# Two-layer conditioned transformer: NSA, MLA and FoX attention, gated FFN

A Trainium2 kernel in raw Bass, and a series of changes to it. Each change is traced through the code, then its result is given.

Five engine programs run side by side over one fixed plan. The sync engine streams weight and modulation units through the four `RAW` slots; the scalar and vector engines split each weight into `WHI` and `WLO`, and the tensor engine forms three products per tile into PSUM banks 0 to 3. Banks 4 to 7 serve transposes, attention and the modulation sums that the vector engine accumulates in `ACC`, while several SBUF rooms are overlaid and reused as the layers advance. Ordering between engines is by semaphores: `Signal.tick` records the running count under a key, `loop` reserves a range for a hardware loop, and `at` returns the count recorded for a key. Layer 0 runs the NSA and MLA pairs, layer 1 the FoX pairs, each followed by a residual addition and an FFN.

## The inputs

The reference program's inputs, by name, type and shape:

~~~text
x: float32 [1, 256, 2048]
c: float32 [1, 2048]
positions: int32 [1, 256]
rel_bias: float32 [32, 8]
ada_w: float32 [2, 2048, 12288]
ada_b: float32 [2, 12288]
norm_mix: float32 [2, 2048]
norm_ffn: float32 [2, 2048]
ffn_w1: float32 [2, 2048, 5632]
ffn_w3: float32 [2, 2048, 5632]
ffn_w2: float32 [2, 5632, 2048]
even_w_in: float32 [1, 2048, 3672]
even_w_out: float32 [1, 2048, 2048]
nsa_gate_b: float32 [1, 24]
nsa_cmp_pos_k: float32 [1, 32, 128]
nsa_cmp_w1_k: float32 [1, 4096, 256]
nsa_cmp_w2_k: float32 [1, 256, 128]
nsa_cmp_pos_v: float32 [1, 32, 128]
nsa_cmp_w1_v: float32 [1, 4096, 256]
nsa_cmp_w2_v: float32 [1, 256, 128]
mla_q_norm: float32 [1, 512]
mla_w_uq: float32 [1, 512, 1536]
mla_kv_norm: float32 [1, 512]
mla_w_ukv: float32 [1, 512, 2048]
fox_w_in: float32 [1, 2048, 8208]
fox_w_out: float32 [1, 2048, 2048]
fox_f_b: float32 [1, 16]
fox_q_norm: float32 [1, 128]
fox_k_norm: float32 [1, 128]
final_norm: float32 [2048]
~~~

## The kernel

This version passes the check below. Parts that the changes do not touch are left out, as marked.

~~~python
from contextlib import ExitStack
import numpy as np
import concourse.bass as bass
import concourse.mybir as mybir
F32, F32R, BF16, I32 = mybir.dt.float32, mybir.dt.float32r, mybir.dt.bfloat16, mybir.dt.int32
ALU, ACT, AX = mybir.AluOpType, mybir.ActivationFunctionType, mybir.AxisListType
P, T, D, FF = 128, 256, 2048, 5632
KT = D // P
EPS, NEG = 1e-6, -1e30
RING = 4
SH1, SC1, G1, SH2, SC2, G2 = range(6)
N_CMP, CMP_LEN, CMP_STRIDE = 15, 32, 16
NSA_SCALE, MLA_SCALE, FOX_SCALE = 128 ** -0.5, 192 ** -0.5, 128 ** -0.5
BUCKET_FROM = [1, 2, 3, 4, 5, 6, 7, 8, 9, 10, 11, 12, 13, 14, 15, 16, 23, 32, 46, 64, 91, 128, 182, 256,
               363, 512, 725, 1024, 1449, 2048, 2897]
C_ID, C_UT, C_ONE, C_NEG, C_THR, C_INV, C_CM, C_CN = 0, 128, 256, 384, 512, 513, 545, 575
C_ALL = 605
V_C, V_MIX, V_FFN, V_QN, V_KVN, V_FQ, V_FK, V_PK = 0, 16, 48, 80, 84, 88, 89, 90
V_PV, V_ADA = 122, 154
def constants():
    c = np.zeros((P, C_ALL), np.float32)
    i = np.arange(P)
# ... lines 23 to 26 left out
    c[:, C_THR] = np.tile(np.array([NEG] + BUCKET_FROM, np.float32), 4)
# ... lines 28 to 34 left out
class Unit:
    def __init__(self, kind, s, n, w_before, a_before, src=None, nk=0, cols=0, kt0=0):
        self.kind, self.s, self.n, self.w_before, self.a_before = kind, s, n, w_before, a_before
        self.src, self.nk, self.cols, self.kt0 = src, nk, cols, kt0
class Chunk:
    def __init__(self, name, i, units, buf, before):
        self.name, self.i, self.units, self.buf, self.before = name, i, units, buf, before
        self.w = [u for u in units if u.kind == "w"]
        self.key = (name, i)
class Signal:
    def __init__(self, sem, known):
        self.sem, self.known, self.noted, self.value = sem, known, {}, 0
    def tick(self, ins, key, by=1):
        ins.then_inc(self.sem, by)
        self.value += by
        self.noted[key] = self.value
    def loop(self, key, n):
        self.noted[key] = self.value
        self.value += n
    def at(self, key):
        return self.known[key] if self.known else 1
class Plan:
    def __init__(self):
        self.s = self.w = self.a = 0
        self.last = [None, None]
        self.kinds = []
    def unit(self, kind, **kw):
        u = Unit(kind, self.s, self.w if kind == "w" else self.a, self.w, self.a, **kw)
        self.s += 1
        self.w += kind == "w"
        self.a += kind == "a"
        self.kinds.append(kind)
        return u
    def chunk(self, name, i, weights, ada=0, buf=None):
        units, done = [], 0
        for j, (src, nk, cols, kt0) in enumerate(weights):
            units.append(self.unit("w", src=src, nk=nk, cols=cols, kt0=kt0))
            while done < ada * (j + 1) // len(weights):
                units.append(self.unit("a"))
# ... lines 74 to 78 left out
class Up:
    def __init__(self, plan, layer, part, first, n, ada):
        self.layer, self.first, self.n, self.ada = layer, first, n, ada
        self.key = ("up", layer, part)
        self.na = 4 if ada else 0
        self.s0, self.w0, self.a0, self.before = plan.s, plan.w, plan.a, list(plan.last)
        self.pattern = []
        for j in range(8):
            self.pattern.append(("w", j))
            if ada and j < 4:
                self.pattern.append(("a", j))
        assert self.s0 % RING == 0 and len(self.pattern) % RING == 0 and self.w0 % 2 == 0
        assert plan.kinds[-RING:] == ["w"] * RING
        for _ in range(n):
            for kind, _j in self.pattern:
                plan.unit(kind)
        plan.last = [self.key + ("gate",), self.key + ("up",)]
    def at(self, kind, j):
        return self.pattern.index((kind, j))
class Machine:
    def __init__(self, nc, t, ctx, known):
        self.nc, self.known, self.signals = nc, known, {}
        self.ctx = ctx
        def sb(name, shape, dt=F32):
            return ctx.enter_context(nc.sbuf_tensor(name, shape, dt))
        def overlay(*groups):
            size, made = 0, []
            for group in groups:
                with ExitStack() as one:
                    made.append([one.enter_context(nc.sbuf_tensor(n, s, d)) for n, s, d in group])
                size = max(size, sum(4 * int(np.prod(s[1:])) for _, s, _ in group))
            sb("room_" + groups[0][0][0], [P, size // 4])
            return made
        self.X = sb("X", [P, 2, D])
        self.ACC = sb("ACC", [P, D])
        self.RAW = sb("RAW", [P, RING, 2048])
        self.WHI = sb("WHI", [P, 2, 2048], F32R)
        self.WLO = sb("WLO", [P, 2, 2048], F32R)
        ((self.AHI, self.ALO), (self.O, self.BF, self.BHI, self.BLO, self.W2C, self.HCT, self.KCT, self.VCN),
         (_, self.KN, self.KRT, self.RP)) = overlay(
            [("AHI", [P, KT, T], F32R), ("ALO", [P, KT, T], F32R)],
            [("O", [P, 16, T], F32), ("BF", [P, 32, 30], F32), ("BHI", [P, 32, 30], F32R),
             ("BLO", [P, 32, 30], F32R), ("W2C", [P, 2, 2, P], F32), ("HCT", [P, 2, 30], F32),
             ("KCT", [P, 32], F32), ("VCN", [P, 2, P], F32)],
            [("O_ROOM", [P, 16, T], F32), ("KN", [P, 8, T], F32), ("KRT", [P, T], F32), ("RP", [P, 2, 8, 64], F32)])
        (self.GHI, self.GLO), (self.XT, self.CQH, self.CQL), (self.QN, self.QR), (self.KT_F, self.V_F) = overlay(
            [("GHI", [P, KT, T], F32R), ("GLO", [P, KT, T], F32R)],
            [("XT", [P, 16, T], F32), ("CQH", [P, 8, T], F32R), ("CQL", [P, 8, T], F32R)],
            [("QN", [P, 8, T], F32), ("QR", [P, 8, T], F32)],
            [("KT_F", [P, 16, T], F32), ("V_F", [P, 2, D], F32)])
        (self.BIAS, self.NV), (self.MV,), (self.QT_F,) = overlay(
            [("BIAS", [P, 8, 384], F32), ("NV", [P, 2, 2, 256], F32)],
            [("MV", [P, 2, 8, P], F32)],
            [("QT_F", [P, 16, T], F32)])
        self.GROW = sb("GROW", [P, D])
        self.ST = sb("ST", [P, 2, 512])
        self.S2 = sb("S2", [P, 2, 512])
        self.TF = sb("TF", [P, 4, T])
        self.L = sb("L", [P, 2, 2, 384])
        self.PT = sb("PT", [P, 2, 2, 384])
        self.CON = sb("CON", [P, C_ALL])
        self.IDB = sb("IDB", [P, P], BF16)
        self.NEGB = sb("NEGB", [P, P], BF16)
        self.VC = sb("VC", [P, V_ADA + 192])
        self.COND = sb("COND", [P, KT])
        self.GS = sb("GS", [P, 4, KT])
        self.SHM = sb("SHM", [P, 4, KT])
        self.MD = sb("MD", [P, KT])
        self.GATES = sb("GATES", [P, 2, 24])
        self.GB = sb("GB", [P, 24])
        self.FB = sb("FB", [P, 16])
        self.ANG = sb("ANG", [P, 4, 32])
        (self.KRR, self.KRO, self.COS, self.SIN), (self.Z, self.CUM) = overlay(
            [("KRR", [P, 2, 64], F32), ("KRO", [P, 2, 64], F32), ("COS", [P, 2, 32], F32), ("SIN", [P, 2, 32], F32)],
            [("Z", [P, 4, 2, 16], F32), ("CUM", [P, 2, 16], F32)])
        self.PI = sb("PI", [P, 2], I32)
        self.PF = sb("PF", [P, 2])
        self.SS = sb("SS", [P, 8])
        self.RS = sb("RS", [P, 4, 8])
        self.MX, self.NM, self.SM, self.RC = (sb(n, [P, 2, 4]) for n in ("MX", "NM", "SM", "RC"))
        self.MC = sb("MC", [P, 16])
        self.SC = sb("SC", [P, 3, 16])
        G = self.GROW
        self.POST_I, self.POST = G[:, 0:256].bitcast(I32), G[:, 256:512]
        self.PSG = G[:, 576:640]
        self.RB, self.RBS, self.DL, self.DL2, self.DL3 = (G[:, 640 + 8 * i:648 + 8 * i] for i in range(5))
        self.TBL = G[:, 704:752].bitcast(BF16).rearrange("p (a g h) -> p a g h", a=3, g=4)
        self.VROWS = [self.TF[:, 2 * (i // 2):2 * (i // 2) + 1, P * (i % 2):P * (i % 2) + P].rearrange("p a b -> p (a b)") for i in range(4)]
        self.OH = [s[:].rearrange("p a b -> p (a b)").bitcast(BF16)[:, 0:2048].rearrange("p (i t) -> p i t", t=P)
                   for s in (self.ST, self.S2)]
        self.PS = ctx.enter_context(nc.psum_tensor("PS", [P, 8, 512], F32))
        self.ID, self.UT, self.ONE = (self.CON[:, c:c + P] for c in (C_ID, C_UT, C_ONE))
        self.raw_full = [ctx.enter_context(nc.semaphore(f"raw_full{i}")) for i in range(RING)]
        self.make_plan(t)
    def __getitem__(self, name):
        if name not in self.signals:
            self.signals[name] = Signal(self.ctx.enter_context(self.nc.semaphore(name)),
                                        self.known.get(name) if self.known else None)
        return self.signals[name]
    def acc(self, buf):
        return self.PS[:, 2 * buf:2 * buf + 2, :]
    def tps(self, k):
        return self.PS[:, 4 + 2 * k:6 + 2 * k, :].rearrange("p a (b t) -> p (a b) t", t=T)
    def xb(self, p):
        s = self.TF if p % 2 else self.S2
        return s[:].rearrange("p a b -> p (a b)")[:, 0:768].rearrange("p (h s) -> p h s", h=2)
    def make_plan(self, t):
        plan = self.plan = Plan()
        def rows(w, cols, n, per=4, tiles=KT):
            return [(w[k * P:(k + per) * P, cols:cols + n].rearrange("(k p) n -> p k n", p=P), per, n, k)
                    for k in range(0, tiles, per)]
# ... lines 190 to 249 left out
    def staged_by(self, key):
        return "st_copied" if key[0] in ("cmp", "mla") or key in [("even_in", i) for i in range(5)] else "st_ready"
    def t_freed_by(self, key):
        if key[0] in ("norm",) or key in (("even_in", 5), ("even_in", 6)):
            return ("tf_ready", key)
        if key[0] in ("even_o", "up", "fox_g"):
            return ("lo_split", key)
        return ("t_read", key)
    def w_view(self, tile, u):
        return tile[:, (u.s if tile is self.RAW else u.n) % (RING if tile is self.RAW else 2), 0:u.nk * u.cols]
def flat(tile):
    return tile.rearrange("p a b -> p (a b)")
def sync_program(block, nc, t, out, m):
    @block.sync
    def _(sp):
        kinds = m.plan.kinds
        def load(u):
            if u.s >= RING:
                if kinds[u.s - RING] == "w":
                    sp.wait_ge(m["lo_ready"].sem, u.w_before - sum(k == "w" for k in kinds[u.s - RING + 1:u.s]))
                else:
                    sp.wait_ge(m["ada_used"].sem, u.a_before - sum(k == "a" for k in kinds[u.s - RING + 1:u.s]))
            slot, full = u.s % RING, m.raw_full[u.s % RING]
            if u.kind == "a":
                layer, seg = m.ADA[u.n // KT]
                kt = u.n % KT
                sp.dma_start(m.RAW[:, slot, :], t["ada_w"][layer][P * kt:P * kt + P, D * seg:D * seg + D]).then_inc(full, 16)
                return
            dst = m.w_view(m.RAW, u).rearrange("p (k n) -> p k n", n=u.cols)
            if isinstance(u.src, tuple):
                sp.dma_start(dst[:, :, 0:24], u.src[0]).then_inc(full, 16)
                m[f"kr_full{slot}"].tick(sp.dma_start(dst[:, :, 24:88], u.src[1]), u.kt0, 16)
            else:
                sp.dma_start(dst, u.src).then_inc(full, 16)
        def load_chunks(chunks):
            for c in chunks:
                for u in c.units:
                    load(u)
        def load_up(up):
            w1, w3 = t["ffn_w1"][up.layer], t["ffn_w3"][up.layer]
            layer, seg = m.ADA[up.a0 // KT] if up.ada else (0, 0)
            with sp.Fori(0, up.n) as i:
                for j, (kind, n) in enumerate(up.pattern):
                    if j < RING:
                        sp.wait_ge(m["lo_ready"].sem, i * 8 + (up.w0 - (RING - 1 - j)))
                    else:
                        held, k = up.pattern[j - RING]
                        if held == "w":
                            sp.wait_ge(m["lo_ready"].sem, i * 8 + (up.w0 + k + 1))
                        else:
                            sp.wait_ge(m["ada_used"].sem, i * 4 + (up.a0 + k + 1))
                    slot = j % RING
                    if kind == "a":
                        src = t["ada_w"][layer][bass.ds(i * (4 * P) + P * n, P), D * seg:D * seg + D]
                        sp.dma_start(m.RAW[:, slot, :], src).then_inc(m.raw_full[slot], 16)
                    else:
                        src = (w1 if n < 4 else w3)[512 * (n % 4):512 * (n % 4) + 512, bass.ds(i * 512 + 512 * up.first, 512)]
                        sp.dma_start(m.RAW[:, slot, :].rearrange("p (k n) -> p k n", n=512),
                                     src.rearrange("(k p) n -> p k n", p=P)).then_inc(m.raw_full[slot], 16)
        m["con_full"].tick(sp.dma_start(m.CON[:], t["const_table"][:, :]), 0, 16)
        for at, src in ((V_C, t["c"].rearrange("a (k p) -> (a k) p", p=P)),
                        (V_MIX, t["norm_mix"].rearrange("a (k p) -> (a k) p", p=P)),
                        (V_FFN, t["norm_ffn"].rearrange("a (k p) -> (a k) p", p=P)),
                        (V_QN, t["mla_q_norm"].rearrange("a (k p) -> (a k) p", p=P)),
                        (V_KVN, t["mla_kv_norm"].rearrange("a (k p) -> (a k) p", p=P)),
                        (V_FQ, t["fox_q_norm"]), (V_FK, t["fox_k_norm"]), (V_PK, t["nsa_cmp_pos_k"][0])):
            m["vec_full"].tick(sp.dma_start(m.VROWS[0][at:at + src.shape[0], :], src), "all", 16)
        m["vec_full"].tick(sp.dma_start(m.VROWS[1][0:32, :], t["nsa_cmp_pos_v"][0]), "all", 16)
        for i in range(2):
            m["vec_full"].tick(sp.dma_start(m.VROWS[2 + i][0:96, :], t["ada_b"][i].rearrange("(k p) -> k p", p=P)), "all", 16)
        for u in m.prologue[:RING]:
            load(u)
        pos = t["positions"]
        m["pos_full"].tick(sp.dma_start(m.POST_I, pos[0:1, :].to_broadcast([P, T])), "all", 16)
        m["pos_full"].tick(sp.dma_start(m.PI[:], pos[0].rearrange("(b p) -> p b", p=P), allow_slow_non_contiguous=True), "all", 16)
        for g in range(4):
            m["pos_full"].tick(sp.dma_start(m.RB[32 * g:32 * g + 32, :], t["rel_bias"][:, :]), "all", 16)
        sp.wait_ge(m["zeroed"].sem, m["zeroed"].at("shifted"))
        for g in range(4):
            m["pos_full"].tick(sp.dma_start(m.RBS[32 * g + 1:32 * g + 32, :], t["rel_bias"][0:31, :]), "all", 16)
# ... lines 330 to 335 left out
        load_chunks(m.even_in)
        sp.wait_ge(m["w_used"].sem, m.even_in[-1].w[-1].n + 1)
        for i, n in enumerate(("nsa_cmp_w2_k", "nsa_cmp_w2_v")):
            m["w2c_full"].tick(sp.dma_start(m.W2C[:, i], t[n][0].rearrange("(k p) n -> p k n", p=P)), "all", 16)
# ... lines 340 to 350 left out
        for tb in range(2):
            sp.wait_ge(m["result"].sem, m["result"].at(tb))
            m["stored"].tick(sp.dma_start(out[0, P * tb:P * tb + P, :], m.X[:, tb, :]), "all", 16)
        sp.wait_ge(m["stored"].sem, m["stored"].at("all"))
def gpsimd_program(block, nc, t, out, m):
    @block.gpsimd
    def _(pool):
        m["zeroed"].tick(pool.memset(m.RBS, 0.0), "shifted")
        m["zeroed"].tick(pool.memset(m.TBL, 0.0), "table")
        rows = [t["ada_b"][layer:layer + 1, D * seg:D * seg + D] for layer, seg in ((0, G1), (0, G2), (1, G1), (1, G2))]
        rows.append(t["final_norm"].rearrange("(a n) -> a n", a=1))
        last_use = [("bias_kept", 5), ("y_added", ("out0", 3)), ("y_added", ("down02", 3)), ("y_added", ("out1", 3)),
                    ("y_added", ("down12", 3))]
        for k, row in enumerate(rows):
            name, key = last_use[k]
            pool.wait_ge(m[name].sem, m[name].at(key))
            m["grow_bias"].tick(pool.dma_start(m.GROW[:], row.to_broadcast([P, D])), k, 16)
            pool.wait_ge(m["grow_bias"].sem, m["grow_bias"].at(k))
def scalar_program(block, nc, t, out, m):
    @block.scalar
    def _(act):
        A = nc.scalar.activation
        def wait(name, key):
            act.wait_ge(m[name].sem, m[name].at(key))
        def hi(u):
            act.wait_ge(m.raw_full[u.s % RING], 16 * (u.s // RING + 1))
            if isinstance(u.src, tuple):
                wait(f"kr_full{u.s % RING}", u.kt0)
            if u.n >= 2:
                act.wait_ge(m["w_used"].sem, u.n - 1)
            A(m.w_view(m.WHI, u), m.w_view(m.RAW, u), ACT.Copy).then_inc(m["hi_ready"].sem, 1)
        def prep(c, ks):
            for k in ks:
                if k < len(c.w):
                    hi(c.w[k])
        def chunk_done(c):
            act.wait_ge(m["w_used"].sem, c.w[-1].n + 1)
        def split_hi(key, dst, src):
            m["hi_split"].tick(A(dst, src, ACT.Copy), key)
        def run(chunks, first=lambda c: None, second=lambda c: None):
            for i, c in enumerate(chunks):
                prep(c, (0, 1))
                if i:
                    first(chunks[i - 1])
                prep(c, (2, 3))
                if i:
                    second(chunks[i - 1])
            first(chunks[-1])
            second(chunks[-1])
        def root(key, n):
            wait("rs_in", key)
            m["rs_root"].tick(A(m.RS[:, 1, 0:n], m.RS[:, 0, 0:n], ACT.Sqrt), key)
        def squares(key, src, junk):
            for tb in range(2):
                m["ss_ready"].tick(A(junk(tb), src(tb), ACT.Square, accum_out=m.SS[:, tb:tb + 1]), key)
            root(key, 2)
        def x_squares(key):
            squares(key, lambda tb: m.X[:, tb, :], lambda tb: flat(m.AHI[:, 8 * tb:8 * tb + 8, :]))
        def norm(n, ready):
            wait(*ready)
            x_squares(("norm", n))
            for g in range(4):
                wait("tf_ready", ("norm", n, g))
                split_hi(("norm", n, g), m.AHI[:, 4 * g:4 * g + 4, :], m.TF[:])
        wait("vc_ready", 0)
        m["silu_done"].tick(A(m.COND[:], m.VC[:, V_C:V_C + KT], ACT.Silu), "cond")
        wait("ang_ready", 0)
        m["trig_ready"].tick(A(m.SIN[:], m.ANG[:, 0:2, :], ACT.Sin), 0)
        m["trig_ready"].tick(A(m.COS[:], m.ANG[:, 2:4, :], ACT.Sin), 0)
        norm(0, ("x_full", "all"))
        def even_first(c):
            if c.i == 7:
                wait("gates_in", c.key)
                m["gates_ready"].tick(A(m.GATES[:], m.GATES[:], ACT.Sigmoid), 0)
                return
            chunk_done(c)
            if c.i < 5:
                wait("t_done", m.before_batch[c.key])
                m["st_copied"].tick(A(m.ST[:], m.acc(c.buf), ACT.Copy), c.key)
                if c.i >= 3:
                    m["nv_ready"].tick(A(m.NV[:, c.i - 3], m.acc(c.buf)[:, :, 256:512], ACT.Copy), c.key)
            else:
                squares(c.key, lambda tb: m.acc(c.buf)[:, tb, :], lambda tb: m.S2[:, tb, :])
        def even_second(c):
            if c.i in (5, 6):
                wait("tf_ready", c.key)
                split_hi(c.key, m.CQH[:, 4 * (c.i - 5):4 * (c.i - 5) + 4, :], m.TF[:])
# ... lines 438 to 480 left out
        def ffn(parts):
            for up, down in parts:
# ... lines 483 to 485 left out
                def hi_at(i, j):
                    s = up.at("w", j)
                    act.wait_ge(m.raw_full[s % RING], i * (16 * per // RING) + 16 * ((up.s0 + s) // RING + 1))
                    act.wait_ge(m["w_used"].sem, i * 8 + (up.w0 + j - 1))
                    A(m.WHI[:, j % 2, :], m.RAW[:, s % RING, :], ACT.Copy).then_inc(m["hi_ready"].sem, 1)
                silu.loop(up.key + ("base",), up.n)
                hs.loop(up.key, up.n)
                with act.Fori(0, up.n) as i:
                    for j in range(4):
                        hi_at(i, j)
                    act.wait_ge(m["t_done"].sem, i + (t0 + 1))
                    A(m.GHI[:, bass.ds(i * 4, 4), :], m.tps(0), ACT.Copy).then_inc(hs.sem, 1)
                    hi_at(i, 4)
                    hi_at(i, 5)
                    act.wait_ge(m["w_used"].sem, i * 8 + (up.w0 + 4))
                    act.wait_ge(m["st_ready"].sem, i + (st0 + 1))
                    A(m.S2[:], m.acc(0), ACT.Silu).then_inc(silu.sem, 1)
                    hi_at(i, 6)
                    hi_at(i, 7)
# ... lines 505 to 545 left out
        def fox_g_first(c):
            chunk_done(c)
            if c.i:
                wait("st_ready", ("fox_g", c.i - 1))
            m["og_ready"].tick(A(m.S2[:], m.acc(c.buf), ACT.Sigmoid), c.key)
        def fox_g_second(c):
            wait("t_done", c.key)
            split_hi(c.key, m.GHI[:, 4 * c.i:4 * c.i + 4, :], m.tps(0))
# ... lines 554 to 559 left out
def tensor_program(block, nc, t, out, m):
    @block.tensor
    def _(pe):
        mm, turn = nc.tensor.matmul, nc.tensor.transpose
        def wait(name, key):
            pe.wait_ge(m[name].sem, m[name].at(key))
        def product(u_n, nk, cols, stat, dst, first, last, rows=2):
            whi, wlo = (w[:, u_n % 2, 0:nk * cols].rearrange("p (k n) -> p k n", n=cols) for w in (m.WHI, m.WLO))
            for k in range(nk):
                for tb in range(rows):
                    xh, xl = stat(k, tb)
                    mm(dst(tb), xh, whi[:, k, :], start=first and k == 0, stop=False)
                    mm(dst(tb), xh, wlo[:, k, :], start=False, stop=False)
                    ins = mm(dst(tb), xl, whi[:, k, :], start=False, stop=last and k == nk - 1)
            return ins
        def halves(hi, lo, at):
            return lambda k, tb: (hi[:, at + k, P * tb:P * tb + P], lo[:, at + k, P * tb:P * tb + P])
        def unit(c, j, stat, ready, rows=2):
            u = c.w[j]
            if j == 0 and c.before:
                wait(*m.freed_by(c.before))
            if ready:
                wait(*ready)
            pe.wait_ge(m["lo_ready"].sem, u.n + 1)
            ins = product(u.n, u.nk, u.cols, stat, lambda tb: m.acc(c.buf)[0:P if rows == 2 else 30, tb, 0:u.cols],
                          j == 0, j == len(c.w) - 1, rows)
            ins.then_inc(m["w_used"].sem, 1)
        def finish(v):
            pe.wait_ge(m["ada_used"].sem, KT * (v + 1))
            if v == 4:
                wait("o_ready", 7)
            if m.ADA[v][1] in (G1, G2):
                for q in range(4):
                    if q >= 2:
                        wait("row_read", (v, q - 2))
                    m["ada_sum"].tick(mm(m.PS[:, 6 + q % 2, :], m.ONE, m.ACC[:, 512 * q:512 * q + 512], start=True, stop=True), (v, q))
            else:
                bank = 5 if v < 2 else 6
                for j in range(KT):
                    ins = mm(m.PS[:, bank, j:j + 1], m.ACC[:, P * j:P * j + P], m.ONE[:, 0:1], start=True, stop=True)
                m["ada_sum"].tick(ins, (v, 3))
        def batch(key, blocks, k=0, st=True):
            if st:
                wait(m.staged_by(key), key)
            earlier = m.before_batch.get(key)
            if earlier:
                if key[0] in ("norm", "even_o") and key[2 if key[0] == "norm" else 1] > 0:
                    i = key[2] if key[0] == "norm" else key[1]
                    earlier = key[:-1] + (i - 2,) if i >= 2 else None
                if earlier:
                    wait(*m.t_freed_by(earlier))
            for dst, src, n in blocks:
                ins = turn(dst, src, m.CON[0:n, C_ID:C_ID + n])
            m["t_done"].tick(ins, key)
        def staged(key, starts, k=0, tile=None):
            tile = m.ST if tile is None else tile
            batch(key, [(m.tps(k)[:, j, P * tb:P * tb + P], tile[:, tb, s:s + P], P)
                        for j, s in enumerate(starts) for tb in range(2)], k)
        def run(chunks, stat, ready, after=lambda c: None, rows=2):
            for i, c in enumerate(chunks):
                if c.key in m.finish_at:
                    finish(m.finish_at[c.key])
                for j, u in enumerate(c.w):
                    unit(c, j, stat(c, u), ready(c, j), rows)
                    if j == min(1, len(c.w) - 1) and i:
                        after(chunks[i - 1])
            after(chunks[-1])
        def norm(n):
            for g in range(4):
                staged(("norm", n, g), range(0, 512, P), g % 2, (m.ST, m.S2)[g % 2])
# ... lines 630 to 647 left out
        def even_after(c):
            if c.i < 7:
                staged(c.key, (0, P) if c.i in (3, 4) else range(0, 512, P))
# ... lines 651 to 707 left out
        def turn_p(p):
            wait("exp_done", p)
            if p > 0:
                wait("pt_ready", p - 1)
            for j in range(2):
                for s in range(3):
                    ins = turn(m.PS[:, 4 + j, P * s:P * s + P], m.L[:, p % 2, j, P * s:P * s + P], m.ID)
            m["p_turned"].tick(ins, p)
        def values(p):
            name, h0 = m.pairs[p]
            wait("pt_ready", p)
            if p > 0:
                wait("o_ready", p - 1)
            for j in range(2):
                h = h0 + j
# ... lines 723 to 735 left out
        def attend(a, b, ahead=lambda p: None):
            ahead(a)
            scores(a)
            for p in range(a, b):
                if p + 1 < b:
                    ahead(p + 1)
                    scores(p + 1)
                if p > a:
                    values(p - 1)
                turn_p(p)
            values(b - 1)
        attend(0, 8)
        def mla_after(c):
            staged(c.key, (0, 192) if c.i < 4 else (0, 256))
        run(m.mla_in, lambda c, u: halves(m.CQH, m.CQL, 0 if c.i < 4 else 4), lambda c, j: ("lo_split", ("even_in", 5 if c.i < 4 else 6)), mla_after)
        rr = flat(m.S2[:]).rearrange("p (b h n) -> p b h n", b=2, h=8)
        wait("rope_ready", 0)
        for k in range(2):
            batch(("rope", k), [(m.tps(k)[0:64, j, P * tb:P * tb + P], rr[:, tb, 4 * k + j, :], P) for j in range(4) for tb in range(2)], st=False)
        batch(("rope", 2), [(m.tps(0)[0:64, 0, P * tb:P * tb + P], m.KRO[:, tb, :], P) for tb in range(2)], st=False)
        wait("t_read", ("rope", 2))
        wait("heads_kept", ("mla", 7))
        attend(8, 12)
        wait("o_ready", 11)
        for g in range(4):
            batch(("even_o", g), [(m.tps(g % 2)[:, j, P * tb:P * tb + P], m.O[:, 4 * g + j, P * tb:P * tb + P], P)
                                  for j in range(4) for tb in range(2)], st=False)
        run(m.even_out, lambda c, u: halves(m.GHI, m.GLO, u.kt0), lambda c, j: ("lo_split", ("even_o", j)))
        norm(1)
        def ffn(parts, n_norm):
            for k, (up, down) in enumerate(parts):
                st, td = m["st_ready"], m["t_done"]
                s0, st0, lo0 = m["silu_done"].at(up.key + ("base",)), st.at(up.key), m["lo_split"].at(up.key)
                if up.key in m.finish_at:
                    finish(m.finish_at[up.key])
# ... lines 771 to 775 left out
                with pe.Fori(0, up.n) as i:
                    for j in range(8):
                        buf = j // 4
                        if j == 0:
                            pe.wait_ge(m["silu_done"].sem, i + s0)
                        if j == 4:
                            pe.wait_ge(st.sem, i + (st0 + 1))
                        pe.wait_ge(m["lo_ready"].sem, i * 8 + (up.w0 + j + 1))
                        product(j, 4, 512, halves(m.AHI, m.ALO, 4 * (j % 4)), lambda tb: m.acc(buf)[:, tb, :],
                                j % 4 == 0, j % 4 == 3).then_inc(m["w_used"].sem, 1)
# ... lines 786 to 805 left out
        def fox_after(c):
            if c.i < 8:
                staged(c.key, range(0, 512, P))
# ... lines 809 to 823 left out
        wait("t_read", ("fox", 7))
        wait("heads_kept", ("fox", 11))
        attend(12, 20, cumulate)
        run(m.fox_g, lambda c, u: halves(m.AHI, m.ALO, u.kt0), lambda c, j: None, lambda c: staged(c.key, range(0, 512, P)))
# ... lines 828 to 830 left out
def vector_program(block, nc, t, out, m):
    @block.vector
    def _(dve):
        V = nc.vector
        TS, TT, STT = V.tensor_scalar, V.tensor_tensor, V.scalar_tensor_tensor
        def wait(name, key):
            dve.wait_ge(m[name].sem, m[name].at(key))
        def link(ins):
            s = m["dve_step"]
            s.tick(ins, "any")
            dve.wait_ge(s.sem, s.value)
        def lo(u):
            dve.wait_ge(m["hi_ready"].sem, u.n + 1)
            if u.n >= 2:
                dve.wait_ge(m["w_used"].sem, u.n - 1)
            TT(m.w_view(m.WLO, u), m.w_view(m.RAW, u), m.w_view(m.WHI, u).bitcast(F32), ALU.subtract).then_inc(m["lo_ready"].sem, 1)
        def ada(u):
            v, kt = u.n // KT, u.n % KT
            dve.wait_ge(m.raw_full[u.s % RING], 16 * (u.s // RING + 1))
            raw = m.RAW[:, u.s % RING, :]
            if kt == 0:
                if v:
                    wait("ada_sum", (v - 1, 3))
                TS(m.ACC[:], raw, m.COND[:, 0:1], None, ALU.mult).then_inc(m["ada_used"].sem, 1)
            else:
                dve.wait_ge(m["ada_used"].sem, u.n)
                STT(out=m.ACC[:], in0=raw, scalar=m.COND[:, kt:kt + 1], in1=m.ACC[:], op0=ALU.mult, op1=ALU.add).then_inc(m["ada_used"].sem, 1)
        def finish(v):
            layer, seg = m.ADA[v]
            n = 2 * layer + (seg >= SH2)
            if seg in (G1, G2):
                wait("grow_bias", 2 * layer + (seg == G2))
                for q in range(4):
                    wait("ada_sum", (v, q))
                    row = m.GROW[:, 512 * q:512 * q + 512]
                    m["row_read"].tick(TT(row, m.PS[:, 6 + q % 2, :], row, ALU.add), (v, q))
                dve.wait_ge(m["row_read"].sem, m["row_read"].value)
                return
            wait("ada_sum", (v, 3))
            bias = m.VC[:, V_ADA + 96 * layer + KT * seg:V_ADA + 96 * layer + KT * seg + KT]
            total = m.PS[:, 5 if v < 2 else 6, 0:KT]
            if seg in (SH1, SH2):
                link(TT(m.SHM[:, n, :], total, bias, ALU.add))
            else:
                gain = m.VC[:, (V_MIX if seg == SC1 else V_FFN) + KT * layer:][:, 0:KT]
                link(TT(m.MD[:], total, bias, ALU.add))
                link(STT(out=m.GS[:, n, :], in0=m.MD[:], scalar=1.0, in1=gain, op0=ALU.add, op1=ALU.mult))
        def chunk_done(c):
            dve.wait_ge(m["w_used"].sem, c.w[-1].n + 1)
        def run(chunks, first=lambda c: None, second=lambda c: None):
# ... lines 881 to 895 left out
            second(chunks[-1])
        def inverse_root(key, n, size):
            s = slice(0, n)
            wait("sq_summed" if key[0] == "fox" else "ss_ready", key)
# ... lines 900 to 906 left out
        def split_lo(key, dst, src, hi):
            wait("hi_split", key)
            m["lo_split"].tick(TT(dst, src, hi.bitcast(F32), ALU.subtract), key)
        def norm(n):
            inverse_root(("norm", n), 2, D)
            def scaled(g):
                if g >= 2:
                    wait("t_done", ("norm", n, g - 2))
                elif ("norm", n, 0) in m.before_batch:
                    wait("t_done", m.before_batch[("norm", n, 0)])
                for tb in range(2):
                    ins = TS((m.ST, m.S2)[g % 2][:, tb, :], m.X[:, tb, 512 * g:512 * g + 512], m.RS[:, 3, tb:tb + 1], None, ALU.mult)
                    m["st_ready"].tick(ins, ("norm", n, g))
# ... lines 920 to 963 left out
        def steps(q):
            tb, i0 = (0, 16 * q) if q < 2 else (1, 16 * (q - 2))
            if q >= 2:
                wait("bias_sum", q - 2)
            for i in range(16):
                ins = TS(m.OH[q % 2][:, i, :], m.POST[:, P * tb:P * tb + P], m.PSG[:, i0 + i:i0 + i + 1], m.CON[:, C_THR:C_THR + 1],
                         ALU.subtract, ALU.is_ge)
            m["oh_ready"].tick(ins, q)
        def keep_bias(q):
            tb, s0 = (0, 64 * q) if q < 2 else (1, 64 * (q - 2))
            wait("bias_sum", q)
            dst = m.BIAS[:, :, P * tb + s0:P * tb + s0 + 64].rearrange("p h s -> p s h")
            m["bias_kept"].tick(V.tensor_copy(dst, m.PS[:, 6 + q % 2, :].rearrange("p (s h) -> p s h", h=8)), q)
        wait("silu_done", "cond")
        for k, u in enumerate(m.prologue):
            ada(u)
            if k % 3 == 2 and k // 3 < 6:
                steps(k // 3)
                if k // 3:
                    keep_bias(k // 3 - 1)
            if k == 15:
                finish(0)
        keep_bias(5)
        finish(1)
        wait("x_full", "all")
        norm(0)
        def even_first(c):
            if c.i == 7:
                chunk_done(c)
                V.tensor_copy(m.KRR[:], m.acc(c.buf)[:, :, 24:88])
                m["gates_in"].tick(TT(m.GATES[:], m.acc(c.buf)[:, :, 0:24], m.GB[:].unsqueeze(1).to_broadcast([P, 2, 24]), ALU.add), c.key)
            elif c.i >= 5:
                inverse_root(c.key, 2, 512)
# ... lines 997 to 1047 left out
        def cmp_mask(at):
            return m.CON[:, at:at + 30].rearrange("p (b n) -> p b n", b=2).unsqueeze(2).to_broadcast([P, 2, 8, 15])
        def spread(col):
            return col.unsqueeze(2).to_broadcast([P, 16, 15])
# ... lines 1052 to 1106 left out
        def attend(a, b, between=lambda p: None):
            for p in range(a, b):
                logits(p)
                between(p)
                if p > a:
                    outputs(p - 1)
            outputs(b - 1)
        def nsa_between(p):
            for u in m.nsa_ada[2 * p:2 * p + 2]:
                ada(u)
        attend(0, 8, nsa_between)
        def mla_second(c):
            wait("t_done", c.key)
            dst, h = (m.QN, 2 * c.i) if c.i < 4 else (m.KN, 2 * (c.i - 4))
            m["t_read"].tick(V.tensor_copy(dst[:, h:h + 2, :], m.tps(0)[:, 0:2, :]), c.key)
        run(m.mla_in, second=mla_second)
        wait("heads_kept", ("mla", 3))
        wait("trig_ready", 0)
        rr = flat(m.S2[:]).rearrange("p (b h n) -> p b h n", b=2, h=8)
# ... lines 1126 to 1143 left out
        def residual(c):
            chunk_done(c)
            cols = slice(512 * c.i, 512 * c.i + 512)
            y = m.TF[:].rearrange("p (b j) t -> p b (j t)", b=2)
            m["y_read"].tick(TT(y, m.acc(c.buf), m.GROW[:, cols].unsqueeze(1).to_broadcast([P, 2, 512]), ALU.mult), c.key)
            dve.wait_ge(m["y_read"].sem, m["y_read"].value)
            m["y_added"].tick(TT(m.X[:, :, cols], m.X[:, :, cols], y, ALU.add), c.key)
        run(m.even_out, residual)
        norm(1)
        def ffn(parts):
            for up, down in parts:
# ... lines 1155 to 1157 left out
                if up.ada:
                    wait("ada_sum", (up.a0 // KT - 1, 3))
                    link(V.memset(m.ACC[:], 0.0))
                m["st_ready"].loop(up.key, up.n)
                m["lo_split"].loop(up.key, up.n)
                per = len(up.pattern)
                with dve.Fori(0, up.n) as i:
                    for s, (kind, j) in enumerate(up.pattern):
                        slot, full = s % RING, 16 * ((up.s0 + s) // RING + 1)
                        if kind == "a":
                            dve.wait_ge(m.raw_full[slot], i * (16 * per // RING) + full)
                            dve.wait_ge(m["ada_used"].sem, i * 4 + (up.a0 + j))
                            STT(out=m.ACC[:], in0=m.RAW[:, slot, :], scalar=m.COND[:, bass.ds(i * 4 + j, 1)], in1=m.ACC[:],
                                op0=ALU.mult, op1=ALU.add).then_inc(m["ada_used"].sem, 1)
                            continue
                        dve.wait_ge(m["hi_ready"].sem, i * 8 + (up.w0 + j + 1))
                        dve.wait_ge(m["w_used"].sem, i * 8 + (up.w0 + j - 1))
                        TT(m.WLO[:, j % 2, :], m.RAW[:, slot, :], m.WHI[:, j % 2, :].bitcast(F32), ALU.subtract).then_inc(m["lo_ready"].sem, 1)
                        if j == 1:
                            dve.wait_ge(m["w_used"].sem, i * 8 + up.w0)
                            dve.wait_ge(m["silu_done"].sem, i + s0)
                            dve.wait_ge(m["t_done"].sem, i + t0)
                            TT(m.ST[:], m.S2[:], m.acc(1), ALU.mult).then_inc(m["st_ready"].sem, 1)
                        if j == 3:
                            dve.wait_ge(m["hi_split"].sem, i + (h0 + 1))
                            at = bass.ds(i * 4, 4)
                            TT(m.GLO[:, at, :], m.tps(0), m.GHI[:, at, :].bitcast(F32), ALU.subtract).then_inc(m["lo_split"].sem, 1)
                def last_hidden(c):
                    dve.wait_ge(m["w_used"].sem, up.w0 + 8 * up.n)
                    dve.wait_ge(m["silu_done"].sem, s0 + up.n)
                    dve.wait_ge(m["t_done"].sem, t0 + up.n)
                    m["st_ready"].tick(TT(m.ST[:], m.S2[:], m.acc(1), ALU.mult), up.key + ("last",))
                def last_split(c):
                    split_lo(up.key + ("last",), m.GLO[:, 0:4, :], m.tps(0), m.GHI[:, 0:4, :])
# ... lines 1192 to 1224 left out
        def fox_second(c):
            if c.i < 8:
                wait("t_done", c.key)
                dst, gain = ((m.QT_F, V_FQ), (m.KT_F, V_FK))[c.i // 4]
                at = 4 * (c.i % 4)
                m["t_read"].tick(TS(dst[:, at:at + 4, :], m.tps(0), m.VC[:, gain:gain + 1], None, ALU.mult), c.key)
        run(m.fox_in, fox_first, fox_second)
        attend(12, 20)
        def fox_g_first(c):
            wait("og_ready", c.key)
            wait("t_done", m.before_batch[c.key])
            o = m.QT_F[:, 4 * c.i:4 * c.i + 4, :].rearrange("p h (b d) -> p b h d", b=2)
            m["st_ready"].tick(TT(m.ST[:].rearrange("p b (h d) -> p b h d", h=4), m.S2[:].rearrange("p b (h d) -> p b h d", h=4), o, ALU.mult), c.key)
        def fox_g_second(c):
            split_lo(c.key, m.GLO[:, 4 * c.i:4 * c.i + 4, :], m.tps(0), m.GHI[:, 4 * c.i:4 * c.i + 4, :])
        dve.wait_ge(m["o_ready"].sem, m["o_ready"].value)
        run(m.fox_g, fox_g_first, fox_g_second)
        run(m.fox_out, residual)
# ... lines 1243 to 1249 left out
def program(nc, t, out, known=None):
    with ExitStack() as ctx:
        m = Machine(nc, t, ctx, known)
        block = ctx.enter_context(nc.Block())
        for engine in (sync_program, gpsimd_program, scalar_program, tensor_program, vector_program):
            engine(block, nc, t, out, m)
    return {name: s.noted for name, s in m.signals.items()}
NAMES = ["x", "c", "positions", "rel_bias", "ada_w", "ada_b", "norm_mix", "norm_ffn", "ffn_w1", "ffn_w3", "ffn_w2",
# ... lines 1258 to 1260 left out
def declare(nc, arrays):
    t = {n: nc.dram_tensor("in_" + n, a.shape, mybir.dt.from_np(a.dtype), kind="ExternalInput").ap() for n, a in arrays.items()}
    return t, nc.dram_tensor("out", (1, T, D), F32, kind="ExternalOutput").ap()
# ... lines 1264 to 1275 left out
~~~

## The check

Each version is built for the chip and then run in the instruction-level simulator with its race detector on. The run must end, and the outputs must be finite and agree with the reference within bounds. A version can fail by a data race (a PSUM bank conflict among them), a semaphore race, a deadlock, NaN or inf, wrong values, a read of memory that it has not written, or a refusal by the build. The simulator fills memory that was never written with NaN and refuses most reads of bytes that still belong to an earlier tile.

## Change 1, to the kernel above

~~~diff
--- before.py
+++ after.py
@@ -44,9 +44,12 @@
 class Signal:
     def __init__(self, sem, known):
         self.sem, self.known, self.noted, self.value = sem, known, {}, 0
+        self.engines=set()
     def tick(self, ins, key, by=1):
         ins.then_inc(self.sem, by)
         self.value += by
+        self.engines.add(ins.ins.engine if hasattr(ins,'ins') else None)
+        assert len(self.engines)==1, (self.sem, self.engines)
         self.noted[key] = self.value
     def loop(self, key, n):
         self.noted[key] = self.value
@@ -413,7 +416,7 @@
                 wait("tf_ready", ("norm", n, g))
                 split_hi(("norm", n, g), m.AHI[:, 4 * g:4 * g + 4, :], m.TF[:])
         wait("vc_ready", 0)
-        m["silu_done"].tick(A(m.COND[:], m.VC[:, V_C:V_C + KT], ACT.Silu), "cond")
+        m["cond_ready"].tick(A(m.COND[:], m.VC[:, V_C:V_C + KT], ACT.Silu), 0)
         wait("ang_ready", 0)
         m["trig_ready"].tick(A(m.SIN[:], m.ANG[:, 0:2, :], ACT.Sin), 0)
         m["trig_ready"].tick(A(m.COS[:], m.ANG[:, 2:4, :], ACT.Sin), 0)
@@ -974,7 +977,7 @@
             wait("bias_sum", q)
             dst = m.BIAS[:, :, P * tb + s0:P * tb + s0 + 64].rearrange("p h s -> p s h")
             m["bias_kept"].tick(V.tensor_copy(dst, m.PS[:, 6 + q % 2, :].rearrange("p (s h) -> p s h", h=8)), q)
-        wait("silu_done", "cond")
+        wait("cond_ready", 0)
         for k, u in enumerate(m.prologue):
             ada(u)
             if k % 3 == 2 and k // 3 < 6:
~~~

The change gives the `COND` activation its own semaphore, `cond_ready`, in place of `silu_done`, and makes `Signal.tick` assert that each signal is ticked from one engine. Two things are to be checked: whether every wait on `silu_done` in the `ffn` loops still names the right count once the "cond" tick is gone, and whether every signal's ticks come from a single engine as `tick` reads it.

The scalar engine used to tick `silu_done` once under "cond", so each `silu.loop(up.key + ("base",), up.n)` noted a base that counted this tick. Now every base is one lower. The loop body adds one increment per trip, at the `ACT.Silu` into `m.S2`. The tensor engine reads the base through `m["silu_done"].at(up.key + ("base",))` and waits for `i + s0`, so trip i still asks for all earlier loops plus i Silus of its own. The old "cond" wait becomes `wait("cond_ready", 0)`: one tick, noted as 1, stands before the first `ada` reads `COND`.

The printed ticks keep each name in one program: `vec_full` and `stored` in sync, `zeroed` and `grow_bias` in gpsimd, `hi_split` and `ss_ready` in scalar, `t_done` and `ada_sum` in tensor, `st_ready` and `t_read` in vector. Where the producing engine varies, the name varies too: `staged_by` chooses `st_copied` or `st_ready`. Each of these `engines` sets therefore holds one member, and the assertion is met.

Verdict: it passes the check.

Result: the version passed the check.

## Change 2, on top of change 1

This one passes the check and is taken as given; a later change starts from it.

~~~diff
--- before.py
+++ after.py
@@ -103,64 +103,62 @@
         self.nc, self.known, self.signals = nc, known, {}
         self.ctx = ctx
         def sb(name, shape, dt=F32):
-            return ctx.enter_context(nc.sbuf_tensor(name, shape, dt))
+            ten = ctx.enter_context(nc.sbuf_tensor(name, shape, dt))
+            self.__dict__[name] = ten
+            return ten
         def overlay(*groups):
-            size, made = 0, []
+            size = 0
             for group in groups:
                 with ExitStack() as one:
-                    made.append([one.enter_context(nc.sbuf_tensor(n, s, d)) for n, s, d in group])
+                    for n, s, d in group:
+                        self.__dict__[n] = one.enter_context(nc.sbuf_tensor(n, s, d))
                 size = max(size, sum(4 * int(np.prod(s[1:])) for _, s, _ in group))
             sb("room_" + groups[0][0][0], [P, size // 4])
-            return made
-        self.X = sb("X", [P, 2, D])
-        self.ACC = sb("ACC", [P, D])
-        self.RAW = sb("RAW", [P, RING, 2048])
-        self.WHI = sb("WHI", [P, 2, 2048], F32R)
-        self.WLO = sb("WLO", [P, 2, 2048], F32R)
-        ((self.AHI, self.ALO), (self.O, self.BF, self.BHI, self.BLO, self.W2C, self.HCT, self.KCT, self.VCN),
-         (_, self.KN, self.KRT, self.RP)) = overlay(
-            [("AHI", [P, KT, T], F32R), ("ALO", [P, KT, T], F32R)],
-            [("O", [P, 16, T], F32), ("BF", [P, 32, 30], F32), ("BHI", [P, 32, 30], F32R),
-             ("BLO", [P, 32, 30], F32R), ("W2C", [P, 2, 2, P], F32), ("HCT", [P, 2, 30], F32),
-             ("KCT", [P, 32], F32), ("VCN", [P, 2, P], F32)],
-            [("O_ROOM", [P, 16, T], F32), ("KN", [P, 8, T], F32), ("KRT", [P, T], F32), ("RP", [P, 2, 8, 64], F32)])
-        (self.GHI, self.GLO), (self.XT, self.CQH, self.CQL), (self.QN, self.QR), (self.KT_F, self.V_F) = overlay(
-            [("GHI", [P, KT, T], F32R), ("GLO", [P, KT, T], F32R)],
-            [("XT", [P, 16, T], F32), ("CQH", [P, 8, T], F32R), ("CQL", [P, 8, T], F32R)],
-            [("QN", [P, 8, T], F32), ("QR", [P, 8, T], F32)],
-            [("KT_F", [P, 16, T], F32), ("V_F", [P, 2, D], F32)])
-        (self.BIAS, self.NV), (self.MV,), (self.QT_F,) = overlay(
-            [("BIAS", [P, 8, 384], F32), ("NV", [P, 2, 2, 256], F32)],
-            [("MV", [P, 2, 8, P], F32)],
-            [("QT_F", [P, 16, T], F32)])
-        self.GROW = sb("GROW", [P, D])
-        self.ST = sb("ST", [P, 2, 512])
-        self.S2 = sb("S2", [P, 2, 512])
-        self.TF = sb("TF", [P, 4, T])
-        self.L = sb("L", [P, 2, 2, 384])
-        self.PT = sb("PT", [P, 2, 2, 384])
-        self.CON = sb("CON", [P, C_ALL])
-        self.IDB = sb("IDB", [P, P], BF16)
-        self.NEGB = sb("NEGB", [P, P], BF16)
-        self.VC = sb("VC", [P, V_ADA + 192])
-        self.COND = sb("COND", [P, KT])
-        self.GS = sb("GS", [P, 4, KT])
-        self.SHM = sb("SHM", [P, 4, KT])
-        self.MD = sb("MD", [P, KT])
-        self.GATES = sb("GATES", [P, 2, 24])
-        self.GB = sb("GB", [P, 24])
-        self.FB = sb("FB", [P, 16])
-        self.ANG = sb("ANG", [P, 4, 32])
-        (self.KRR, self.KRO, self.COS, self.SIN), (self.Z, self.CUM) = overlay(
-            [("KRR", [P, 2, 64], F32), ("KRO", [P, 2, 64], F32), ("COS", [P, 2, 32], F32), ("SIN", [P, 2, 32], F32)],
-            [("Z", [P, 4, 2, 16], F32), ("CUM", [P, 2, 16], F32)])
-        self.PI = sb("PI", [P, 2], I32)
-        self.PF = sb("PF", [P, 2])
-        self.SS = sb("SS", [P, 8])
-        self.RS = sb("RS", [P, 4, 8])
-        self.MX, self.NM, self.SM, self.RC = (sb(n, [P, 2, 4]) for n in ("MX", "NM", "SM", "RC"))
-        self.MC = sb("MC", [P, 16])
-        self.SC = sb("SC", [P, 3, 16])
+        sb("X", [P, 2, D])
+        sb("ACC", [P, D])
+        sb("RAW", [P, RING, 2048])
+        sb("WHI", [P, 2, 2048], F32R)
+        sb("WLO", [P, 2, 2048], F32R)
+        overlay([("AHI", [P, KT, T], F32R), ("ALO", [P, KT, T], F32R)],
+                [("O", [P, 16, T], F32), ("BF", [P, 32, 30], F32), ("BHI", [P, 32, 30], F32R),
+                 ("BLO", [P, 32, 30], F32R), ("W2C", [P, 2, 2, P], F32), ("HCT", [P, 2, 30], F32),
+                 ("KCT", [P, 32], F32), ("VCN", [P, 2, P], F32)],
+                [("O_ROOM", [P, 16, T], F32), ("KN", [P, 8, T], F32), ("KRT", [P, T], F32), ("RP", [P, 2, 8, 64], F32)])
+        overlay([("GHI", [P, KT, T], F32R), ("GLO", [P, KT, T], F32R)],
+                [("XT", [P, 16, T], F32), ("CQH", [P, 8, T], F32R), ("CQL", [P, 8, T], F32R)],
+                [("QN", [P, 8, T], F32), ("QR", [P, 8, T], F32)],
+                [("KT_F", [P, 16, T], F32), ("V_F", [P, 2, D], F32)])
+        overlay([("BIAS", [P, 8, 384], F32), ("NV", [P, 2, 2, 256], F32)],
+                [("MV", [P, 2, 8, P], F32)],
+                [("QT_F", [P, 16, T], F32)])
+        sb("GROW", [P, D])
+        sb("ST", [P, 2, 512])
+        sb("S2", [P, 2, 512])
+        sb("TF", [P, 4, T])
+        sb("L", [P, 2, 2, 384])
+        sb("PT", [P, 2, 2, 384])
+        sb("CON", [P, C_ALL])
+        sb("IDB", [P, P], BF16)
+        sb("NEGB", [P, P], BF16)
+        sb("VC", [P, V_ADA + 192])
+        sb("COND", [P, KT])
+        sb("GS", [P, 4, KT])
+        sb("SHM", [P, 4, KT])
+        sb("MD", [P, KT])
+        sb("GATES", [P, 2, 24])
+        sb("GB", [P, 24])
+        sb("FB", [P, 16])
+        sb("ANG", [P, 4, 32])
+        overlay([("KRR", [P, 2, 64], F32), ("KRO", [P, 2, 64], F32), ("COS", [P, 2, 32], F32), ("SIN", [P, 2, 32], F32)],
+                [("Z", [P, 4, 2, 16], F32), ("CUM", [P, 2, 16], F32)])
+        sb("PI", [P, 2], I32)
+        sb("PF", [P, 2])
+        sb("SS", [P, 8])
+        sb("RS", [P, 4, 8])
+        for n in ("MX", "NM", "SM", "RC"):
+            sb(n, [P, 2, 4])
+        sb("MC", [P, 16])
+        sb("SC", [P, 3, 16])
         G = self.GROW
         self.POST_I, self.POST = G[:, 0:256].bitcast(I32), G[:, 256:512]
         self.PSG = G[:, 576:640]
~~~

## Change 3, to the kernel above

~~~diff
--- before.py
+++ after.py
@@ -278,7 +278,7 @@
             dst = m.w_view(m.RAW, u).rearrange("p (k n) -> p k n", n=u.cols)
             if isinstance(u.src, tuple):
                 sp.dma_start(dst[:, :, 0:24], u.src[0]).then_inc(full, 16)
-                m[f"kr_full{slot}"].tick(sp.dma_start(dst[:, :, 24:88], u.src[1]), u.kt0, 16)
+                m["kr_full"].tick(sp.dma_start(dst[:, :, 24:88], u.src[1]), u.kt0, 16)
             else:
                 sp.dma_start(dst, u.src).then_inc(full, 16)
         def load_chunks(chunks):
@@ -375,7 +375,7 @@
         def hi(u):
             act.wait_ge(m.raw_full[u.s % RING], 16 * (u.s // RING + 1))
             if isinstance(u.src, tuple):
-                wait(f"kr_full{u.s % RING}", u.kt0)
+                wait("kr_full", u.kt0)
             if u.n >= 2:
                 act.wait_ge(m["w_used"].sem, u.n - 1)
             A(m.w_view(m.WHI, u), m.w_view(m.RAW, u), ACT.Copy).then_inc(m["hi_ready"].sem, 1)
~~~

The change replaces the per-slot `kr_full{slot}` semaphores with one `kr_full` semaphore, in both the load and the wait in `hi`. Two things are to be checked: whether `kr_full` reaching the value noted for a `u.kt0` means that this unit's own columns 24 to 88 have landed, and whether the loads that tick `kr_full` are kept from being in flight together.

A unit with a tuple `src` is loaded by two transfers. The first, into `dst[:, :, 0:24]`, increments `raw_full[slot]`; the second, into `dst[:, :, 24:88]`, now ticks the one `kr_full` by 16. `tick` notes the running total under `u.kt0`, so the first such unit notes 16 and the next 32. In `hi`, the first unit's wait is `kr_full` at 16. The count does not say whose increments make it up.

`load` waits only for the unit RING = 4 places back. A tuple load at place s + 1, s + 2 or s + 3 waits for place s - 3, s - 2 or s - 1 to be consumed, and not for s, so both transfers can be in flight. The Trainium skill's page on DMA says that a transfer's 16 comes as increments from engines finishing independently, and that a later transfer on the same semaphore can fill an earlier one's count. Nine from the first and seven from the second satisfy 16. The `ACT.Copy` into `WHI` can then read columns 24 to 88 of its slot before they have all landed.

Verdict: it fails with a semaphore race.

Result: the version failed with a semaphore race.

~~~text
SemaphoreRace: Activation (I-1490) waits for semaphore $111 kr_full >= 16, which can be met by SP (I-253) (incremented it to 16) and also by SP (I-258) (incremented it to 32): on hardware the wait may pass after either.
~~~

## Change 4, on top of change 2

~~~diff
--- before.py
+++ after.py
@@ -279,7 +279,7 @@
             dst = m.w_view(m.RAW, u).rearrange("p (k n) -> p k n", n=u.cols)
             if isinstance(u.src, tuple):
                 sp.dma_start(dst[:, :, 0:24], u.src[0]).then_inc(full, 16)
-                m[f"kr_full{slot}"].tick(sp.dma_start(dst[:, :, 24:88], u.src[1]), u.kt0, 16)
+                m["kr_full"].tick(sp.dma_start(dst[:, :, 24:88], u.src[1]), u.kt0, 16)
             else:
                 sp.dma_start(dst, u.src).then_inc(full, 16)
         def load_chunks(chunks):
@@ -291,14 +291,11 @@
             layer, seg = m.ADA[up.a0 // KT] if up.ada else (0, 0)
             with sp.Fori(0, up.n) as i:
                 for j, (kind, n) in enumerate(up.pattern):
-                    if j < RING:
-                        sp.wait_ge(m["lo_ready"].sem, i * 8 + (up.w0 - (RING - 1 - j)))
-                    else:
-                        held, k = up.pattern[j - RING]
-                        if held == "w":
-                            sp.wait_ge(m["lo_ready"].sem, i * 8 + (up.w0 + k + 1))
-                        else:
-                            sp.wait_ge(m["ada_used"].sem, i * 4 + (up.a0 + k + 1))
+                    earlier = up.pattern[:max(j - RING + 1, 0)]
+                    w = sum(k == "w" for k, _ in earlier) - max(RING - 1 - j, 0)
+                    a = sum(k == "a" for k, _ in earlier)
+                    sp.wait_ge(m["lo_ready"].sem, i * 8 + (up.w0 + w))
+                    sp.wait_ge(m["ada_used"].sem, i * up.na + (up.a0 + a))
                     slot = j % RING
                     if kind == "a":
                         src = t["ada_w"][layer][bass.ds(i * (4 * P) + P * n, P), D * seg:D * seg + D]
@@ -376,7 +373,7 @@
         def hi(u):
             act.wait_ge(m.raw_full[u.s % RING], 16 * (u.s // RING + 1))
             if isinstance(u.src, tuple):
-                wait(f"kr_full{u.s % RING}", u.kt0)
+                wait("kr_full", u.kt0)
             if u.n >= 2:
                 act.wait_ge(m["w_used"].sem, u.n - 1)
             A(m.w_view(m.WHI, u), m.w_view(m.RAW, u), ACT.Copy).then_inc(m["hi_ready"].sem, 1)
~~~

The change merges the per-slot `kr_full{slot}` semaphores into one `kr_full`, and makes each load in `load_up` wait on both `lo_ready` and `ada_used`. Two things are to be checked: whether `kr_full` reaching the value noted for a `u.kt0` means that unit's own columns have landed, and whether the computed counts cover the unit `RING` places earlier while needing no later load.

Every tuple load adds 16 to the single `kr_full`, and `u.kt0` keys the running total: 16 for the first unit, 32 for the second. `load` holds a unit back only for the one RING = 4 places earlier, so a tuple load up to three places behind another starts while the earlier one may still be moving. By the Trainium skill's DMA page, increments of two transfers in flight on one semaphore mix. `wait("kr_full", u.kt0)` at 16 can pass on ten increments of the first and six of the second. For a tuple unit, `raw_full` covers only `dst[:, :, 0:24]`, so `hi` can copy columns 24 to 88 of `RAW` before they arrive.

In `load_up`, j = 0 to 3 give w = -3 to 0, the old offsets. From j = 4, `earlier` is `up.pattern[:j - 3]`, whose last entry is unit j - 4, so one count covers the slot's holder. The other names only units farther back, which earlier loads already waited for. These counts need no later load; the shared `kr_full` is what breaks.

Verdict: it fails with a semaphore race.

Result: the version failed with a semaphore race.

~~~text
SemaphoreRace: Activation (I-1556) waits for semaphore $111 kr_full >= 16, which can be met by SP (I-253) (incremented it to 16) and also by SP (I-258) (incremented it to 32): on hardware the wait may pass after either.
~~~
